# A change to a kernel

A Trainium2 kernel in Tile. Each change is traced through the code before it is run; then its result is given, and at the end why.

## The inputs

From the reference program:

~~~python
D_MODEL = 1024
BATCH = 1
SEQ = 256
DEPTH = 2
CHUNK = 64
EPS = 1e-6
POOL_WINDOWS = (2, 4, 8, 16)
POOL_GROUP = D_MODEL // 4
POOL_WIDTH = 4 * POOL_GROUP
SGU_LEN = 128
SGU_HEAD_DIM = 128
SGU_WIDTH = D_MODEL
SGU_HEADS = SGU_WIDTH // SGU_HEAD_DIM
GLA_HEADS = 4
GLA_KW = D_MODEL // 2
GLA_VW = D_MODEL
GLA_DK = GLA_KW // GLA_HEADS
GLA_DV = GLA_VW // GLA_HEADS
GLA_RANK = 16
GLA_TAU = 16.0
SB_HEAD_DIM = 128
SB_WIDTH = D_MODEL
SB_HEADS = SB_WIDTH // SB_HEAD_DIM
SB_QBLOCK = 128
EVEN_SIZES = (POOL_WIDTH, SGU_WIDTH, SGU_WIDTH, POOL_WIDTH + SGU_WIDTH)
ODD_SIZES = (GLA_KW, GLA_KW, GLA_VW, GLA_RANK, SB_WIDTH, SB_WIDTH, SB_WIDTH, GLA_VW + SB_WIDTH)
EVEN_IN = sum(EVEN_SIZES)
ODD_IN = sum(ODD_SIZES)
EVEN_MIX = POOL_WIDTH + SGU_WIDTH
ODD_MIX = GLA_VW + SB_WIDTH
N_EVEN = (DEPTH + 1) // 2
N_ODD = DEPTH // 2
DEPTH_2 = 1
HEAD_DIM = 64
ATTN_GROUPS = ((128, 1), (512, 4), (2048, 16))
N_GROUPS = len(ATTN_GROUPS)
ATTN_HEADS_PER_GROUP = 4
Q_BLOCK = 128
def setup_inputs(seed=0):
    out = dict(first_inputs(seed))
    for name, value in second_inputs(seed + 1).items():
        if name != "x":
            out[name + "_2"] = value
    return out
def setup_inputs(seed=0):
    import zlib
    import numpy as np
    out = dict(_drawn_inputs(seed))
    spreads = {}
    factors = {'pool_scale': 3.112,
     'sgu_norm_g': 7.547,
     'gla_gate_b': 7.145,
     'gla_norm_g': 6.054,
     'rwkv_k_k_2': 40.212,
     'rwkv_k_a_2': 3.747,
     'rwkv_ln_w_2': 4.226,
     'rwkv_ln_b_2': 4.034,
     'mix_post_norm_2': 4.131,
     'ffn_pre_norm_2': 12.21,
     'ffn_post_norm_2': 20.811,
     'ple_post_norm_2': 25.306}
    for name, (base, spread) in spreads.items():
        noise = np.random.default_rng([zlib.crc32(name.encode()), seed]).standard_normal(out[name].shape)
        drawn = base * np.exp(spread * noise) if base else spread * noise
        out[name] = __import__('jax').numpy.asarray(drawn.astype(out[name].dtype))
    for name, factor in factors.items():
        out[name] = (out[name] * factor).astype(out[name].dtype)
    return out
~~~

## The kernel

This version passes the check below. Parts that the changes do not touch are left out, as marked.

~~~python
import math
from contextlib import ExitStack, contextmanager
import numpy as np
import concourse.bass as bass
import concourse.tile as tile
from concourse import mybir
from concourse._compat import with_exitstack
F32 = mybir.dt.float32
F32R = mybir.dt.float32r
I32 = mybir.dt.int32
AF = mybir.ActivationFunctionType
ALU = mybir.AluOpType
PSUM = bass.MemoryType.PSUM
P = 128
T = 256
D = 1024
NK = D // P
CHUNK = 1024
# ... lines 19 to 25 stand in the diff
    ("pool_scale", 8), ("sgu_g", 8), ("gate_b", 4), ("gla_g", 8), ("final_g", 8),
    ("mix_pre", 8), ("mu_r", 4), ("mu_k", 4), ("mu_v", 4), ("mu_wa", 1), ("mu_g", 1),
    ("w0", 4), ("a0", 4), ("k_k", 4), ("k_a", 4), ("r_k", 4), ("ln_w", 4), ("ln_b", 4),
    ("mix_post", 8), ("ffn_pre", 8), ("ffn_post", 8),
]
VOFF = {}
_o = 0
for _n, _w in VECS:
    VOFF[_n] = (_o, _w)
    _o += _w
NVEC = _o
# ... lines 37 to 43 stand in the diff
for _g, _l in enumerate(CONSTS):
    _o = 0
    for _n, _w in _l:
        COFF[_n] = (_g, _o, _w)
        _o += _w
NCONST = [sum(w for _, w in l) for l in CONSTS]
def _names(prefix, n):
    return [prefix + str(i) for i in range(n)]
CHUNKS = sum((_names(p, n) for p, n in [
    ("ada0_", 24), ("ada1_", 24), ("even_v", 8), ("even_a", 8), ("even_u", 8), ("pool", 2),
    ("even_g", 16), ("even_o", 16), ("sq", 8), ("sk", 8), ("sv", 8), ("gq", 4), ("gk", 4), ("gv", 8),
    ("odd_g", 16), ("odd_o", 16), ("rr", 4), ("rk", 4), ("rv", 4), ("aq", 6), ("ak", 6), ("av", 6),
    ("gate", 16), ("attn_up", 2), ("rwkv_up", 4), ("w_out", 8), ("ff_in", 32), ("ff_out", 32),
    ("ple", 2), ("ple_g", 8),
]), [])
CIDX = {n: i for i, n in enumerate(CHUNKS)}
def _consts():
    p = np.arange(P)[:, None]
    f = np.arange(P)[None, :]
    z = {}
    z["ident"] = (p == f)
    z["ones"] = np.ones((P, P))
    z["negones"] = -np.ones((P, P))
    z["ntri"] = -(p >= f).astype(np.float64)
# ... lines 68 to 77 stand in the diff
        return [(d >= 0) & (d <= 128), (d >= 0) & (d % 4 == 0), (d >= 0) & (d % 16 == 0)]
    m1 = np.concatenate(valid(p + 128, np.arange(T)[None, :]), 1)
    z["attm"] = np.where(m1, 0.0, -1e30)
    inv = np.float32(10000.0) ** (-np.arange(0, 64, 2, dtype=np.float32) / np.float32(64))
    ang = np.arange(T, dtype=np.float32)[None, :] * inv.astype(np.float32)[np.arange(P) % 32][:, None]
    rope = np.concatenate([np.cos(ang), np.where(p % 64 < 32, -1.0, 1.0) * np.sin(ang)], 1)
    band = np.zeros((P, 4, 272))
    for g, w in enumerate((2, 4, 8, 16)):
        for a, t0, n, s0 in ((0, 0, 144, 0), (144, P, P, P)):
            d = t0 + np.arange(n)[None, :] - s0 - p
            count = np.minimum(t0 + np.arange(n) + 1, w)[None, :]
            band[:, g, a:a + n] = np.where((d >= 0) & (d < w), 1.0 / count, 0.0) - (d == 0)
    z["band"] = band.reshape(P, 4 * 272)
    z["glascan"] = np.tile((np.arange(T) % 64 != 0)[None, :], (P, 1))
    return [np.concatenate([np.asarray(z[n], np.float32).reshape(P, w) for n, w in l], 1)
            for l in CONSTS] + [rope.astype(np.float32)]
def _pack(inp):
    a = {k: np.asarray(v) for k, v in inp.items()}
    f32 = np.float32
    def col(v, w):
        v = v.reshape(-1)
        if v.size < w * P:
            v = np.concatenate([v, np.zeros(w * P - v.size, v.dtype)])
        return v.reshape(w, P).T
    mu = a["rwkv_mu_2"][0]
    vals = {
        "norm_g0": a["norm_g"][0], "norm_g1": a["norm_g"][1],
        "ada_b0": a["ada_b"][0], "ada_b1": a["ada_b"][1], "pool_scale": a["pool_scale"][0],
        "sgu_g": a["sgu_norm_g"][0], "gate_b": a["gla_gate_b"][0], "gla_g": a["gla_norm_g"][0],
        "final_g": a["final_g"], "mix_pre": a["mix_pre_norm_2"][0],
        "mu_r": mu[0:512], "mu_k": mu[512:1024], "mu_v": mu[1024:1536],
        "mu_wa": mu[1536:1600], "mu_g": mu[1600:1696],
        "w0": a["rwkv_w0_2"][0], "a0": a["rwkv_a0_2"][0], "k_k": a["rwkv_k_k_2"][0],
        "k_a": a["rwkv_k_a_2"][0], "r_k": a["rwkv_r_k_2"][0], "ln_w": a["rwkv_ln_w_2"][0],
        "ln_b": a["rwkv_ln_b_2"][0], "mix_post": a["mix_post_norm_2"][0],
        "ffn_pre": a["ffn_pre_norm_2"][0], "ffn_post": a["ffn_post_norm_2"][0],
    }
    vec = np.concatenate([col(vals[n], w) for n, w in VECS], 1)
    def rows(m, n):
        if m.shape[0] < n:
            m = np.concatenate([m, np.zeros((n - m.shape[0],) + m.shape[1:], m.dtype)])
        return m
    def kt(m):
        k = m.shape[0] // P
        return m.reshape(k, P, -1).transpose(1, 0, 2).reshape(P, -1)
    odd = a["odd_in_w"][0]
    win = a["w_in_2"][0]
    lora = np.concatenate([
        rows(np.concatenate([a["rwkv_w2_2"][0], a["rwkv_a2_2"][0]]), P),
        rows(a["rwkv_g2_2"][0], P),
    ], 1)
    mid = np.concatenate([kt(odd[:, 2048:2064]), kt(win[:, 3840:3904]), kt(win[:, 3904:4000])], 1)
    ch = {}
    def cols(name, m, n=P):
        for i in range(m.shape[1] // n):
            ch[name + str(i)] = kt(m[:, i * n:(i + 1) * n])
    def cols_k(name, m, n=P):
        r = CHUNK * P // n
        nb = m.shape[0] // r
        for i in range(m.shape[1] // n):
            for b in range(nb):
                ch[name + str(i * nb + b)] = kt(m[b * r:(b + 1) * r, i * n:(i + 1) * n])
    for l in range(2):
        for i in range(24):
            ch["ada%d_%d" % (l, i)] = a["ada_w"][l][:, i * P:(i + 1) * P].T
    ew = a["even_in_w"][0]
    cols_k("even_a", ew[:, 0:1024], T)
    cols("even_u", ew[:, 1024:2048])
    cols_k("even_v", ew[:, 2048:3072], 1024)
    cols("even_g", ew[:, 3072:5120])
# ... lines 148 to 173 left out
    wall = np.empty((len(CHUNKS), P, CHUNK), f32)
    for n, i in CIDX.items():
        wall[i] = ch[n]
    return {
        "wall": wall,
        "xt": kt(a["x"][0].T),
        "pt": kt(a["p_2"][0, 0].T),
# ... lines 181 to 196 left out
class Net:
    def __init__(self, ctx, tc, dram, out):
# ... lines 199 to 208 left out
        self.ps = pool("ps", 4, space=PSUM)
# ... lines 210 to 214 left out
        self.last = {}
# ... lines 216 to 218 left out
    def v(self, name, i=0, n=1, p0=0, p1=P):
        o, w = VOFF[name]
        return self.vec[p0:p1, o + i:o + i + n]
    def k(self, name):
        g, o, w = COFF[name]
        return self.cst[g][:, o:o + w]
# ... lines 225 to 227 left out
    def s1(self, name="s"):
        return self.s.tile([P, T], F32, tag="s", name=self.nm(name))
    def psum(self, n=512, name="ps"):
        return self.ps.tile([P, n], F32, tag="ps", name=self.nm(name))
    def pmisc(self, shape=(P, 512)):
        return self.pm.tile(list(shape), F32, tag="pm", name=self.nm("pm"))
    def m2(self, name="m", shape=(P, 512)):
        t = self.sp.tile([P, 512], F32, tag="m2", name=self.nm(name), bufs=28)
        return t if len(shape) == 2 else t.rearrange("p (a b) -> p a b", b=shape[-1])
    def b4(self, name="b", n=T):
        t = self.sp.tile([P, 1032], F32, tag="b4", name=self.nm(name), bufs=10)
        w = 1032 if n == P + 1 else 1024
        return t[:, 0:w].rearrange("p (a b) -> p a b", b=n)
    def tiny(self, n, dt=F32):
        return self.tp.tile([P, n], dt, tag="tiny%d" % n, name=self.nm("tn"))
    def mm(self, out, lhsT, rhs, start, stop):
        self.nc.tensor.matmul(out, lhsT, rhs, start=start, stop=stop)
    def o(self, ins):
        if self.pinned:
            self.tc.keep_in_program_order(ins)
        self.last[ins.ins.engine] = ins
    @contextmanager
    def behind(self):
        with ExitStack() as st:
            for ins in list(self.last.values()):
# ... lines 253 to 258 left out
    def tt(self, out, a, b, op=ALU.mult):
        self.o(self.nc.vector.tensor_tensor(out=out, in0=a, in1=b, op=op))
    def ts(self, out, a, s1, s2=None, op0=ALU.mult, op1=ALU.add):
# ... lines 262 to 267 left out
    def act(self, out, a, func=AF.Copy, **k):
        self.o(self.nc.scalar.activation(out=out, in_=a, func=func, **k))
    def dbg(self, name, ap):
        if DBG is not None and name in DBG:
# ... lines 272 to 293 left out
    def hl_tile(self, pool=None, tag="hl"):
        if pool == "m2":
            return self.sp.tile([P, 2, T], F32R, tag="m2", name=self.nm("mhl"), bufs=28)
# ... lines 297 to 302 left out
    def acc_T(self, acc, w, xs, m0, m1, k0=0, first=True, last=True):
        hi, lo = w
        n = len(xs)
        for k, x in enumerate(xs):
# ... lines 307 to 309 left out
            self.mm(acc, wl, x[:, 0, :], False, last and k == n - 1)
    def acc_tok(self, acc, w, xs, j, n0, n1, k0=0, first=True, last=True):
        hi, lo = w
        n = len(xs)
        js = slice(j * P, (j + 1) * P)
        for k, x in enumerate(xs):
# ... lines 316 to 318 left out
            self.mm(acc, x[:, 1, js], wh, False, last and k == n - 1)
    def gemm_T(self, prefix, n, xs, evac, first=0, order=None, pool=None):
        nb = len(xs) // NK
        order = order or list(range(nb))
        for i in range(first, first + n):
            acc = self.pmisc((P, T)) if pool is self.pm else self.psum(T, prefix)
            for b in order:
                w = self.weights(prefix + str(i * nb + b), NK)
                self.acc_T(acc, w, xs[b * NK:(b + 1) * NK], 0, P, first=b == order[0], last=b == order[-1])
            evac(i, acc)
            yield
    def lead(self, names, xs, evacs, pools=(None,) * 3):
        ws = [self.weights(n, NK, p) for n, p in zip(names, pools)]
        accs = [self.psum(T, n) for n in names]
        def rest():
            out = []
            for k, x in enumerate(xs):
                for w, acc in zip(ws, accs):
                    self.acc_T(acc, w, [x], 0, P, k0=k, first=k == 0, last=k == NK - 1)
# ... lines 338 to 342 left out
    def gemm_tok(self, prefix, n, xs, evac, first=0, pool=None):
        for i in range(first, first + n):
            accs = [self.pmisc((P, T)) if pool is self.pm else self.psum(T, prefix) for _ in range(2)]
            for b in range(2):
                w = self.weights(prefix + str(2 * i + b), 4)
                for j in range(2):
                    self.acc_tok(accs[j], w, xs[4 * b:4 * b + 4], j, 0, T, first=b == 0, last=b == 1)
# ... lines 350 to 353 left out
    def run(*gens):
        for g in gens:
            for _ in g:
                pass
    @staticmethod
    def mix(a, b, na=1, nb=1):
        live = [(a, na), (b, nb)]
        while live:
            for g, n in list(live):
                for _ in range(n):
# ... lines 364 to 369 left out
    def weave(a, b, num, den):
        n = 0
        for _ in a:
            n += num
            while n >= den:
                next(b, None)
                n -= den
            yield
        for _ in b:
            yield
    def rsqrt(self, src, n, mul, add, floor=None):
        x, y, t = self.tiny(n), self.tiny(n), self.tiny(n)
        if floor is None:
            self.ts(x, src, mul, add)
# ... lines 384 to 389 left out
        for _ in range(3):
            self.tt(t, y, y)
            self.tt(t, t, x)
            self.stt(y, t, 1.5, y, ALU.add, ALU.mult)
        return y
    def rsqrt_ln(self, src, mul=1.0 / D):
        x, y, t = self.tiny(2), self.tiny(2), self.tiny(2)
        self.act(t, src, AF.Ln, scale=mul, bias=self.eps)
        self.act(y, t, AF.Exp, scale=-0.5)
# ... lines 399 to 402 left out
        self.stt(y, t, 1.5, y, ALU.add, ALU.mult)
        return y
    def rsqrt_all(self, src, mul=1.0 / D):
        x, y, t = self.s1("nx"), self.s1("ny"), self.s1("nt")
        self.act(t, src, AF.Ln, scale=mul, bias=self.eps)
        self.act(y, t, AF.Exp, scale=-0.5)
# ... lines 409 to 412 left out
        self.stt(y, t, 1.5, y, ALU.add, ALU.mult)
        return y
    def all_sums(self, state):
        ps = self.pmisc((P, T))
# ... lines 417 to 420 left out
    def spread(self, y, n=2):
        diag = self.s1()
        for j in range(2):
            self.ts(diag[:, j * P:(j + 1) * P], self.k("ident"), y[:, j:j + 1])
        ps = self.pmisc((P, T))
        for j in range(2):
            js = slice(j * P, (j + 1) * P)
            self.mm(ps[:, js], self.k("ones"), diag[:, js], True, True)
        return ps
    def sq_add(self, state, src, scale=1.0):
        q = self.s1("sq")
        self.act(q, src, AF.Square, scale=scale)
        if state:
            s = self.s1("sqs")
            self.tt(s, state[0], q, ALU.add)
# ... lines 436 to 438 left out
    def col_sums(self, state):
        ps = self.pmisc((P, 2))
# ... lines 441 to 451 left out
    def ada_gate(self, l):
        self.tt(self.ada[:, l, 2, :], self.ada[:, l, 2, :], self.v("ada_b%d" % l, 16, 8), ALU.add)
# ... lines 454 to 458 left out
    def build(self):
# ... lines 460 to 474 left out
        self.x = [self.s1("x") for _ in range(NK)]
# ... lines 476 to 479 left out
        self.act(self.sc, cb, AF.Tanh, scale=0.5)
# ... lines 481 to 484 left out
        self.stt(self.sc, self.sc, 1.0, cb, ALU.add, ALU.mult)
        self.rbc = self.rsqrt_all(self.all_sums(state))
        for l in range(2):
            self.ts(self.b1[:, l, :], self.v("ada_b%d" % l, 8, 8), 1.0, None, op0=ALU.add)
# ... lines 489 to 492 left out
    def mod_consts(self, l, k, dst):
        self.stt(dst[:, 0:1], self.ada[:, l, 1, k:k + 1], self.b1[:, l, k:k + 1], self.v("norm_g%d" % l, k),
                 ALU.add, ALU.mult)
        self.tt(dst[:, 1:2], self.ada[:, l, 0, k:k + 1], self.v("ada_b%d" % l, k), ALU.add)
        return dst[:, 0:1], dst[:, 1:2]
    def modulate(self, l, k, x, rbc):
# ... lines 499 to 504 left out
        self.stt(t[:, 1, :], h, b, t[:, 0, :].bitcast(F32), ALU.add, ALU.subtract)
        return t
    def even(self):
# ... lines 508 to 511 left out
        vps = [self.psum(512) for _ in range(4)]
        hs = []
        for f in range(NK):
# ... lines 515 to 528 left out
            self.stt(t[:, 1, :], h, b, t[:, 0, :].bitcast(F32), ALU.add, ALU.subtract)
            hs.append(t)
            w = hi, lo
            for j in range(2):
                for half in range(2):
                    self.acc_tok(vps[2 * j + half], w, hs[f:f + 1], j, half * 512, half * 512 + 512,
                                 first=f == 0, last=f == NK - 1)
# ... lines 536 to 543 left out
        def spatial():
# ... lines 545 to 549 left out
            self.tt(s2, ss[:, 0:4:2], ss[:, 1:4:2], ALU.add)
            vr = self.rsqrt_ln(s2)
            vh = []
            for i in range(4):
                t = sp.tile([P, 512], F32, tag="vh", name=self.nm("vh"), bufs=4)
                self.act(t, vps[i], AF.Copy, scale=vr[:, i // 2:i // 2 + 1])
                vh.append(t)
            yield
            for h in range(8):
                ps = self.pmisc((P, 2, P))
# ... lines 560 to 563 left out
                self.stt(z.rearrange("p (n t) -> p n t", n=2), ps, self.v("sgu_g", h),
                         sbb[:, h:h + 1, :].to_broadcast([P, 2, P]), ALU.mult, ALU.add)
# ... lines 566 to 575 left out
        def means(g):
            ph[g] = []
            for m in range(2):
                ps = self.pmisc((P, T))
                ms = slice(m * P, (m + 1) * P)
# ... lines 581 to 586 left out
        def pooled(g):
            for m in range(2):
# ... lines 589 to 591 left out
                self.act(y, acc, AF.Copy, scale=self.v("pool_scale", 2 * g + m))
# ... lines 593 to 604 left out
        def prods():
            sg = spatial()
            for g, _ in enumerate(self.gemm_tok("even_a", 4, hs, ev_a, pool=self.pm)):
# ... lines 608 to 615 left out
            for i, _ in enumerate(self.gemm_T("even_u", 8, hs, ev_u)):
# ... lines 617 to 623 left out
            yield from self.gemm_T("even_g", 16, hs, ev_g)
            self.ada_gate(0)
            self.table("natural_log_exp_and_others")
            yield from self.gemm_T("even_o", 8, ys, ev_o)
        x1 = []
        state1 = []
        def ev_o(i, acc):
            t = self.s1("x1")
            self.stt(t, acc, self.ada[:, 0, 2, i:i + 1], self.x[i], ALU.mult, ALU.add)
# ... lines 633 to 639 left out
        self.run(self.weave(prods(), adas(), 1, 1))
# ... lines 641 to 645 left out
    def odd(self):
# ... lines 647 to 655 left out
        def ev_q(i, acc):
            t = self.s1("sq")
            self.act(t, acc, AF.Copy, scale=128.0 ** -0.5)
# ... lines 659 to 668 left out
        def heads(g):
            def one(h):
                yield from self.stick(qs[h], ks[h], [vs[g, j][:, (h % 2) * P:(h % 2 + 1) * P] for j in range(2)], od)
# ... lines 672 to 677 left out
        def proj(g):
            if g > 0:
                yield from self.gemm_T("sq", 2, hs, ev_q, first=2 * g)
            yield from self.gemm_T("sk", 2 if g else 1, hs, ev_k, first=2 * g if g else 1)
            yield from self.gemm_tok("sv", 1, hs, ev_v, first=g)
# ... lines 683 to 685 left out
        with self.behind():
            hs = rest()
# ... lines 688 to 690 left out
        gl = self.gla_in(hs)
# ... lines 692 to 700 left out
        def gates():
            yield from self.gemm_T("odd_g", 8, hs, ev_g, first=8)
        self.mix(self.gla(oc), gates(), 2, 1)
        self.mix(self.gemm_T("odd_g", 8, hs, ev_g), self.ada_gen(1, [(2, k) for k in range(NK)]), 1, 1)
# ... lines 705 to 713 left out
        def ev_o(i, acc):
            t = self.s1("x2")
            self.stt(t, acc, self.ada[:, 1, 2, i:i + 1], self.x[i], ALU.mult, ALU.add)
            u = self.hl_tile()
            self.act(u[:, 0, :], t, AF.Copy, scale=ug[:, i:i + 1])
# ... lines 719 to 722 left out
            self.act(q, t, AF.Square, scale=self.v("final_g", i))
            if s_b:
                s = self.s1("sqs2")
                self.tt(s, s_b[0], q, ALU.add)
# ... lines 727 to 744 left out
        ps = self.pmisc((P, 2))
        for j in range(2):
            self.mm(ps[:, j:j + 1], self.rbc[:, j * P:(j + 1) * P], self.k("ident")[:, 0:1], True, True)
# ... lines 748 to 751 left out
    def stick(self, q, k, v, out):
# ... lines 753 to 755 left out
        z = self.pmisc((P, L))
# ... lines 757 to 761 left out
        self.act(e, e, AF.Exp, scale=-1.0)
# ... lines 763 to 765 left out
        self.stt(n, z, 0.0, e, ALU.max, ALU.add)
# ... lines 767 to 775 left out
        o = self.pmisc((P, T))
# ... lines 777 to 787 left out
    def gla_in(self, hs):
# ... lines 789 to 793 left out
        gv = [sp.tile([P, 1024], F32, tag="gv", name=self.nm("gv"), bufs=2) for _ in range(2)]
        self.gl = gq, gk, gv
        acc = self.psum(T)
        self.acc_T(acc[0:16, :], self.weights_mid(0, 16), hs, 0, 16)
# ... lines 798 to 802 left out
        for i in range(NH):
# ... lines 804 to 806 left out
            self.ts(la[:, i, :], ps, b, 0.0, ALU.add, ALU.min)
            self.act(e[:, i, :], ps, AF.Abs, bias=b)
        yield
        ks = self.gemm_T("gk", 4, hs, lambda i, a: nc.vector.tensor_copy(gk[:, i, :], a))
        qs = self.gemm_T("gq", 4, hs, lambda i, a: self.act(gq[:, i, :], a, AF.Copy, scale=128.0 ** -0.5))
        for i in range(NH):
# ... lines 813 to 815 left out
            self.act(ei, ei, AF.Exp, scale=-1.0)
            self.act(ei, ei, AF.Ln, bias=1.0)
            self.tt(la[:, i, :], la[:, i, :], ei, ALU.subtract)
            nc.vector.tensor_tensor_scan(out=cum[:, i, :], data0=self.k("glascan"), data1=la[:, i, :],
                                         initial=0.0, op0=ALU.mult, op1=ALU.add)
            self.act(ei, cum[:, i, :], AF.Exp, scale=1.0 / 16)
            self.act(la[:, i, :], cum[:, i, :], AF.Exp, scale=-1.0 / 16)
# ... lines 823 to 827 left out
            self.tt(c4(cum[:, i, :]), c4(gk[:, i, :]), c4(ei)[:, :, 63:64].to_broadcast([P, 4, 64]))
        self.gl = gq, gk, gv, cum, e
        yield from self.gemm_tok("gv", 4, hs, lambda i, j, a: self.act(gv[j][:, i * T:(i + 1) * T], a))
    def gla(self, out):
# ... lines 832 to 835 left out
        last = ep.rearrange("p h (c t) -> p (h c) t", t=64)[:, :, 63:64]
        ket = [sp.tile([P, 512], F32, tag="ket", name=self.nm("ket"), bufs=2) for _ in range(2)]
        for j in range(2):
            ps = self.pmisc()
            for h in range(NH):
                nc.tensor.transpose(ps[:, h * P:(h + 1) * P], ke[:, h, j * P:(j + 1) * P], self.k("ident"))
            nc.vector.tensor_copy(ket[j], ps)
        att_ps = self.pmisc((P, 8, 64))
# ... lines 844 to 856 left out
        for h in range(NH):
            S = {}
            for c in range(3):
                j, q = c // 2, 64 * (c % 2)
                ps = self.pmisc((P, T))
# ... lines 862 to 865 left out
                else:
                    self.stt(s, S[c], last[:, 4 * h + c, :], ps, ALU.mult, ALU.add)
# ... lines 868 to 870 left out
            for u in range(2):
                o = self.pmisc((P, T))
                for j in range(2):
                    self.mm(o[:, j * P:(j + 1) * P], gv[j][:, h * T + u * P:h * T + (u + 1) * P],
                            att[:, 2 * h + j, :], True, False)
                    for c in range(max(1, 2 * j), 2 * j + 2):
                        cs = slice(64 * c, 64 * c + 64)
# ... lines 878 to 885 left out
            ps = self.pmisc((P, 2))
# ... lines 887 to 899 left out
    def block2(self):
# ... lines 901 to 916 left out
        def ev_gate(i, acc):
            t = self.s1("gt")
            self.tt(t, acc, self.rbc)
            self.act(t, t, AF.Tanh, scale=0.5)
            gates[i] = t
        fill = self.weave(self.attention(qkv, o_at), self.gemm_T("gate", 16, us, ev_gate), RA, RB)
        self.run(self.weave(self.rwkv(rw, o_rw), fill, RC, RD))
        ms, wa = [], None
        for i in range(8):
# ... lines 926 to 934 left out
            self.stt(a, gates[i], 1.0, pa, ALU.add, ALU.mult)
            b = self.s1("mb")
            self.stt(b, gates[8 + i], 1.0, pr, ALU.add, ALU.mult)
            self.tt(a, a, b, ALU.add)
            t = self.hl_tile()
            self.act(t[:, 0, :], a, AF.Copy, scale=0.5)
# ... lines 941 to 966 left out
        def mixed():
            bc = bcm
            for k in range(NK):
# ... lines 970 to 972 left out
                self.tt(h, t, self.h0[k], ALU.add)
                f = self.hl_tile()
                self.act(f[:, 0, :], h, AF.Copy, scale=self.v("ffn_pre", k))
# ... lines 976 to 988 left out
        self.run(self.weave(self.gemm_T("ff_in", 29, fs, ev_f, first=3), sums(), 1, 2))
# ... lines 990 to 1002 left out
        def after_ffn():
            for k in range(NK):
# ... lines 1005 to 1007 left out
                self.tt(h, t, h1[k], ALU.add)
# ... lines 1009 to 1015 left out
        def ev_p(i, j, acc):
            t = self.s1("pth")
            self.act(t, acc, AF.Tanh, scale=0.5)
            e = pe[j][:, i * T:(i + 1) * T]
            self.stt(e, t, 1.0, e, ALU.add, ALU.mult)
            self.act(t, e, AF.Square, scale=0.5, accum_out=ss[:, j, i:i + 1])
            self.tt(e, e, post[:, i * T:(i + 1) * T])
        ws = [[self.weights("ple_g%d" % (2 * i + b), 4, p) for b, p in enumerate(q)]
              for i, q in enumerate(((wx, wx), (wx, None)))]
        accs = [[self.psum(T, "ple_g") for _ in range(2)] for _ in range(2)]
# ... lines 1026 to 1031 left out
        with self.behind():
            for k, x in enumerate(after_ffn()):
                for i in range(2):
                    for j in range(2):
                        self.acc_tok(accs[i][j], ws[i][k // 4], [x], j, 0, T, k0=k % 4, first=k == 0,
                                     last=k == NK - 1)
# ... lines 1038 to 1042 left out
        def residual():
            for b in range(4):
                j, f = b % 2, b // 2
                ps = self.pmisc()
                for k in range(4):
                    nc.tensor.transpose(ps[:, k * P:(k + 1) * P], h2[4 * f + k][:, j * P:(j + 1) * P], self.k("ident"))
                self.act(h2t[j][:, 512 * f:512 * f + 512], ps)
                yield
        self.run(self.weave(self.gemm_tok("ple_g", 2, hhl, ev_p, first=2), residual(), 2, 1))
# ... lines 1052 to 1055 left out
        for f in range(2):
            for j in range(2):
                a = slice(512 * f, 512 * f + 512)
                o = h2t[j][:, a]
                self.stt(o, pe[j][:, a], r[:, j:j + 1], o, ALU.mult, ALU.add)
                (nc.sync if j else nc.scalar).dma_start(self.out_d[j * P:(j + 1) * P, a], o)
        st.close()
    def ple_in(self, fp):
        pt = fp.tile([P, 2, T], F32, tag="fhl", name="ptin")
        self.nc.sync.dma_start(pt, self.d["pt"].rearrange("p (k t) -> p k t", k=2))
        xs = [self.split(pt[:, k, :], fp, "fhl") for k in range(2)]
# ... lines 1067 to 1074 left out
    def rwkv_first(self):
        us = self.u_hl
        self.early = []
        for off, n in ((128, 64), (640, 96)):
            acc = self.psum(T)
            self.acc_T(acc[0:n, :], self.weights_mid(off, n), us, 0, n)
# ... lines 1081 to 1084 left out
    def rwkv_in(self, us, out):
# ... lines 1086 to 1089 left out
        def shifted(z, name, i, dst, n):
            d = self.s1("shd")
            j = VOFF[name][0] + i - o
            self.act(d[0:n], z[0:n, 1:T + 1], AF.Copy, scale=rest[0:n, j:j + 1])
            self.stt(dst, z[0:n, 0:T], self.v(name, i, p1=n), d[0:n], ALU.mult, ALU.add)
        def padded(acc, n):
            z = self.m2("shz")
# ... lines 1097 to 1104 left out
        for nme in "rkv":
            dst = self.b4("rw_" + nme)
# ... lines 1107 to 1109 left out
            if nme == "r":
                ev(0, self.early.pop(0))
                self.after_norm.close()
                yield from self.gemm_T("rr", 3, us, ev, first=1)
            else:
                yield from self.gemm_T("r" + nme, 4, us, ev)
    def rwkv_prep(self, x):
# ... lines 1117 to 1120 left out
        ident = self.k("ident")
        half = self.kp.tile([P, 16], F32, name="half")
        self.ts(half[:, 0:4], self.v("w0", 0, 4), 0.5)
        self.ts(half[:, 4:8], self.v("a0", 0, 4), 0.5)
        self.ts(half[:, 8:12], self.v("k_a", 0, 4), 0.5)
        self.ts(half[:, 12:16], self.v("k_a", 0, 4), -0.5, 1.0)
        wa, g = x["wa"], x["g"]
        self.act(wa[0:32, :], wa[0:32, :], AF.Tanh)
        tw, ta = self.b4("tw"), self.b4("ta")
        for i in range(4):
            fs = slice(i * P, (i + 1) * P)
            ps = self.pmisc((P, T))
            self.mm(ps, self.lora[0:32, 0, fs], wa[0:32, :], True, True)
            self.act(tw[:, i, :], ps, AF.Tanh, scale=0.5, bias=half[:, i:i + 1])
            ps = self.pmisc((P, T))
            self.mm(ps, self.lora[32:64, 0, fs], wa[32:64, :], True, True)
            self.act(ta[:, i, :], ps, AF.Tanh, scale=0.5, bias=half[:, 4 + i:5 + i])
        yield
        self.act(g[0:96, :], g[0:96, :], AF.Tanh, scale=0.5)
        self.ts(g[0:96, :], g[0:96, :], 0.5, 0.5)
        self.ts(tw, tw, 1.0, None, op0=ALU.add)
        L = self.b4("L", P + 1)
        nc.gpsimd.memset(L[:, :, 0:1], 0.0)
        for i in range(4):
            for c in range(2):
                nc.vector.tensor_tensor_scan(out=L[:, 2 * i + c, 1:P + 1], data0=self.k("ones"),
                                             data1=tw[:, i, c * P:(c + 1) * P], initial=0.0,
                                             op0=ALU.mult, op1=ALU.add)
        Em = self.b4("Em", P + 1)
        self.tt(Em, L, L[:, :, 64:65].to_broadcast([P, 8, P + 1]), ALU.subtract)
        Ep = L
        self.act(Ep, Em, AF.Exp, scale=-DECAY_C / 2)
        self.act(Em, Em, AF.Exp, scale=DECAY_C / 2)
        yield
        c8 = lambda t: t.rearrange("p i (c t) -> p (i c) t", c=2)
        kq = self.b4("kq")
        for i in range(4):
            self.act(kq[:, i, :], k[:, i, :], AF.Square, scale=self.v("k_k", i))
        cps = self.pmisc((P, 16))
        for c in range(2):
            for i in range(4):
                self.mm(cps[:, 8 * c + 2 * i:8 * c + 2 * i + 2], kq[:, i, c * P:(c + 1) * P], self.k("sel"),
                        True, True)
        rn = self.rsqrt(cps, 16, 1.0, 0.0, floor=1e-24)
        exf = kq.rearrange("p i t -> p (i t)")
        nc.vector.tensor_copy(exf.rearrange("p (a b) -> p a b", b=64), rn.unsqueeze(2).to_broadcast([P, 16, 64]))
        yield
        kk = self.b4("kk")
        for i in range(4):
            ps = self.pmisc((P, T))
            for c in range(2):
                nc.tensor.transpose(ps[:, c * P:(c + 1) * P], exf[:, c * 512 + i * P:c * 512 + (i + 1) * P], ident)
            self.stt(kk[:, i, :], k[:, i, :], self.v("k_k", i), ps)
        bv = self.b4("bv")
        for i in range(4):
            f = self.s1("fk")
            self.ts(f, ta[:, i, :], half[:, 8 + i:9 + i], half[:, 12 + i:13 + i])
            self.tt(k[:, i, :], k[:, i, :], f)
            self.stt(f, r[:, i, :], self.v("r_k", i), k[:, i, :])
            ps = self.pmisc((P, T))
            self.mm(ps, self.k("bd"), f, True, True)
            self.tt(bv[:, i, :], ps, v[:, i, :])
            yield
        R = self.b4("R")
        self.tt(c8(R), c8(r), Ep[:, :, 1:P + 1])
        yield
        self.ts(ta, ta, -0.5, -0.5)
        B = ta
        self.tt(B, ta, kk)
        self.tt(c8(B), c8(B), Em[:, :, 1:P + 1])
        yield
        A = kk
        self.tt(c8(A), c8(kk), Ep[:, :, 0:P])
        K = k
        self.tt(c8(K), c8(k), Em[:, :, 1:P + 1])
        fac = self.tiny(4)
        self.tt(fac, Ep[:, 0:8:2, P:P + 1].rearrange("p a b -> p (a b)"),
                Em[:, 1:8:2, 0:1].rearrange("p a b -> p (a b)"))
        def to_tok(src, c):
            ps = self.pmisc()
            for i in range(4):
                nc.tensor.transpose(ps[:, i * P:(i + 1) * P], src[:, i, c * P:(c + 1) * P], ident)
            t = self.m2("tok")
            self.act(t, ps)
            return t
        V = [to_tok(v, c) for c in range(2)]
        Bt, Kt = to_tok(B, 0), to_tok(K, 0)
        x["prep"] = A, R, B, K, V, Bt, Kt, bv, g, fac
        yield
    def rwkv(self, x, outs):
        sp, nc = self.sp, self.nc
        A, R, B, K, V, Bt, Kt, bv, g, fac = x["prep"]
        ident = self.k("ident")
        self.stage = "rwlev"
        bcast = lambda m: m.unsqueeze(1).to_broadcast([P, 4, P])
        strict = bcast(self.k("armask")[:, 0:P])
        causal = bcast(self.k("armask")[:, P:2 * P])
        def gram(X, Y, c, hh, mask):
            q, cs = slice(64 * hh, 64 * hh + 64), slice(c * P, (c + 1) * P)
            ps = self.pmisc((P, 4, P))
            for i in range(4):
                self.mm(ps[:, i, :], X[q, i, cs], Y[q, i, cs], True, True)
            t = self.m2("G", (P, 4, P))
# ... lines 1224 to 1231 stand in the diff
        for n, gr in enumerate(groups):
            G[gr] = gram(B, A, *gr, strict)
            nc.sync.dma_start(gd[n, 0:P * 512].rearrange("(p x) -> p x", x=512), G[gr].rearrange("p a b -> p (a b)"))
            yield
        src = gd.rearrange("n (b x) -> (n b) x", x=PITCH)[:, 0:16 * 512].rearrange("b (r i c) -> b r i c", i=4, c=P)
        for i in range(4):
            nc.sync.dma_start(bl[32 * i:32 * i + 32], src[:, :, i, 0:16])
        for _ in range(NY1):
            yield
        for t in range(1, 15):
            w = self.sp.tile([P, 56], F32, tag="fs", name=self.nm("fs"), bufs=2)
            w = w[:, 0:t * (15 - t)].rearrange("p (a b) -> p a b", a=t)
            shape = [P, t, 15 - t]
            self.tt(w, bl[:, 0:t, t:t + 1].to_broadcast(shape), bl[:, t:t + 1, t + 1:16].to_broadcast(shape))
            self.tt(bl[:, 0:t, t + 1:16], bl[:, 0:t, t + 1:16], w, ALU.add)
        self.tt(bl, bl, self.k("eye16").rearrange("p (a b) -> p a b", a=16), ALU.add)
# ... lines 1248 to 1293 stand in the diff
        heads = [(h, h // 2, h % 2, slice(64 * h, 64 * h + 64), slice(64 * (h % 2), 64 * (h % 2) + 64))
                 for h in range(8)]
        for c in range(2):
            cs = slice(c * P, (c + 1) * P)
            ak = [gram(K, A, c, hh, strict) for hh in range(2)]
            rb = [gram(B, R, c, hh, causal) for hh in range(2)]
            rk = [gram(K, R, c, hh, causal) for hh in range(2)]
            yield
            ps = self.pmisc()
            for h, i, hh, hs, q in heads:
                if c and hh == 0:
                    self.mm(ps[:, i * P:(i + 1) * P], A[:, i, cs], S0[:, i, :], True, False)
                self.mm(ps[:, hs], ak[hh][:, i, :], V[c][:, hs], c == 0, c == 0 or hh == 1)
            R0 = self.m2("R0")
            self.act(R0, ps)
# ... lines 1309 to 1315 stand in the diff
            ps = self.pmisc()
            for h, i, hh, hs, q in heads:
                if c and hh == 0:
                    self.mm(ps[:, i * P:(i + 1) * P], R[:, i, cs], S0[:, i, :], True, False)
                self.mm(ps[:, hs], rb[hh][:, i, :], U[:, hs], c == 0, False)
                self.mm(ps[:, hs], rk[hh][:, i, :], V[c][:, hs], False, c == 0 or hh == 1)
            if c == 0:
                pst = self.pmisc((P, 4, 64))
                for h, i, hh, hs, q in heads:
                    self.mm(pst[q, i, :], Bt[:, hs], U[:, hs], True, False)
                    self.mm(pst[q, i, :], Kt[:, hs], V[0][:, hs], False, True)
                S0 = self.m2("S0", (P, 4, P))
                nc.gpsimd.memset(S0, 0.0)
                for q in (0, 64):
                    qs = slice(q, q + 64)
                    self.tt(S0[qs, :, qs], pst[qs], fac[qs].unsqueeze(2).to_broadcast([64, 4, 64]))
            yield
            Y = self.m2("Y", (P, 8, 64))
            self.act(Y.rearrange("p h d -> p (h d)"), ps)
            mu = self.tiny(8)
            nc.vector.reduce_sum(out=mu, in_=Y, axis=mybir.AxisListType.X)
            self.ts(mu, mu, 1.0 / 64)
            self.tt(Y, Y, mu.unsqueeze(2).to_broadcast([P, 8, 64]), ALU.subtract)
            sq = self.m2("Ysq", (P, 8, 64))
            self.act(sq, Y, AF.Square)
            va = self.tiny(8)
            nc.vector.reduce_sum(out=va, in_=sq, axis=mybir.AxisListType.X)
            rs = self.rsqrt(va, 8, 1.0 / 64, GN_EPS)
            self.tt(Y, Y, rs.unsqueeze(2).to_broadcast([P, 8, 64]))
            ys.append(Y.rearrange("p h d -> p (h d)"))
            yield
        for i in range(4):
            ps = self.pmisc((P, T))
            for c in range(2):
                nc.tensor.transpose(ps[:, c * P:(c + 1) * P], ys[c][:, i * P:(i + 1) * P], ident)
            t = sp.tile([P, T], F32, tag="ot", name=self.nm("orw"), bufs=2)
            self.act(t, ps, AF.Identity, scale=self.v("ln_w", i), bias=self.v("ln_b", i))
            self.tt(t, t, bv[:, i, :], ALU.add)
            pg = self.pmisc((P, T))
            self.mm(pg, self.lora[0:96, 1, i * P:(i + 1) * P], g[0:96, :], True, True)
            self.tt(t, t, pg)
# ... lines 1357 to 1362 stand in the diff
        ident = self.k("ident")
        cr = self.s1("cosr")
        sr = self.s1("sinr")
        nc.scalar.dma_start(cr, self.d["rope"][:, 0:T])
        nc.scalar.dma_start(sr, self.d["rope"][:, T:2 * T])
        self.tt(cr, cr, self.rbc)
        self.tt(sr, sr, self.rbc)
        rot = {}
        def rope(pre):
            raw = {}
            def ev(i, acc):
                if i % 2 == 0:
                    raw[i // 2] = self.m2("raw", (P, 2, T))
                t = raw[i // 2]
                self.act(t[:, i % 2, :], acc)
                if i % 2:
                    sw = self.m2("swp", (P, 2, T))
                    for a in range(4):
                        b = a ^ 1
                        nc.gpsimd.dma_start(sw[32 * a:32 * a + 32], t[32 * b:32 * b + 32])
                    o = self.m2("rot", (P, 2, T))
                    bc = lambda m: m.unsqueeze(1).to_broadcast([P, 2, T])
                    self.tt(o, t, bc(cr))
                    self.tt(sw, sw, bc(sr))
                    self.tt(o, o, sw, ALU.add)
                    rot[pre, i // 2] = o
            yield from self.gemm_T(pre, 6, us, ev)
        yield from rope("aq")
        yield from rope("ak")
        va = [self.b4("va").rearrange("p a b -> p (a b)")[:, 0:768] for _ in range(2)]
        yield from self.gemm_tok("av", 3, us,
                                 lambda i, j, a: self.act(va[j][:, i * T:(i + 1) * T], a, AF.Copy,
                                                          scale=self.r_u[:, j:j + 1]))
        out["qkv"] = rot, va
    def attention(self, x, outs):
        sp, nc = self.sp, self.nc
        rot, va = x["qkv"]
        ident = self.k("ident")
        osb = []
        for j in range(2):
            n = P * (j + 1)
            o_ps = self.pmisc((P, T))
            rden = self.kp.tile([P, 4], F32, name=self.nm("rden"))
            for h in range(4):
                q = slice(64 * (h % 2), 64 * (h % 2) + 64)
                s = self.b4("sc").rearrange("p a b -> p (a b)")[:, 0:3 * n]
                mx = self.tiny(3)
                for g in range(3):
                    ps = self.pmisc((P, n))
                    self.mm(ps, rot["aq", g][q, h // 2, j * P:(j + 1) * P], rot["ak", g][q, h // 2, 0:n], True, True)
                    nc.vector.tensor_tensor_reduce(
                        out=s[:, g * n:(g + 1) * n], in0=ps, in1=self.k("attm")[:, g * T + T - n:(g + 1) * T],
                        scale=1.0, scalar=-3e38, op0=ALU.add, op1=ALU.max, accum_out=mx[:, g:g + 1])
                nb = self.tiny(1)
                nc.vector.reduce_max(out=nb, in_=mx, axis=mybir.AxisListType.X)
                self.ts(nb, nb, -0.125)
                den = self.tiny(1)
                self.act(s, s, AF.Exp, scale=0.125, bias=nb, accum_out=den)
                nc.vector.reciprocal(rden[:, h:h + 1], den)
                yield
                nblk = 3 * (j + 1)
                pts = []
                for b0 in range(0, nblk, 4):
                    nb_ = min(4, nblk - b0)
                    ps = self.pmisc((P, 4, P))
                    for b in range(nb_):
                        nc.tensor.transpose(ps[:, b, :], s[:, (b0 + b) * P:(b0 + b + 1) * P], ident)
                    pt = self.m2("aPT", (P, 4, P))
                    self.act(pt[:, 0:nb_, :], ps[:, 0:nb_, :])
                    pts += [pt[:, b, :] for b in range(nb_)]
# ... lines 1433 to 1438 left out
            self.tt(o, o_ps.rearrange("p (h d) -> p h d", h=4), rden.unsqueeze(2).to_broadcast([P, 4, 64]))
            osb.append(o.rearrange("p h d -> p (h d)"))
        for i in range(2):
            ps = self.pmisc((P, T))
            for j in range(2):
                nc.tensor.transpose(ps[:, j * P:(j + 1) * P], osb[j][:, i * P:(i + 1) * P], ident)
# ... lines 1445 to 1447 left out
            outs.append(self.split(t, "m2"))
# ... lines 1449 to 1452 left out
_INS = ["wall", "xt", "pt", "vec", "c", "ple_post", "gate_w", "lora", "mid", "sguw", "sgub", "cst0", "cst1", "cst2", "cst3", "rope"]
def kernel(**inputs):
    import concourse.bacc as _bacc
    import concourse.tile as _tile
    from concourse.bass_utils import run_bass_kernel_spmd as _run
# ... lines 1458 to 1460 left out
    for name in _INS:
        a = np.ascontiguousarray(packed[name])
        arrays[f"in_{name}_dram"] = a
        args.append(nc.dram_tensor(f"in_{name}_dram", a.shape, mybir.dt.from_np(a.dtype), kind="ExternalInput").ap())
# ... lines 1465 to 1469 left out
~~~

## The check

Each version is built for the chip and then run in the instruction-level simulator with its race detector on. The run must end, and the outputs must be finite and agree with the reference within bounds. A version can fail by a data race, a semaphore race, a deadlock, NaN or inf, wrong values, a read of memory that it has not written, or a refusal by the build. The simulator fills memory that was never written with NaN and refuses most reads of bytes that still belong to an earlier tile. Tile gives a tile its slot at its first write; tiles of one tag take their slots in the order in which the code first writes them, while other ready work may be reordered; a deadlock over slots is found when the kernel is built. The race detector takes semaphore waits and drains, with what follows from them, as order. Queue order serves between TensorE's matmuls and transposes, except in the row-tile case below; on another engine it does not order a compute instruction's write after an earlier compute instruction's read, whatever the distance. It also counts as data races, when nothing orders them, two engines on one PSUM bank and 32-partition quadrant, reads included; two matmuls from different row tiles of one tiling mode into one bank and quadrant; and two Pool instructions in which different Q7 cores both read or both write the same 16 partitions, the cores being counted from each operand's start partition. A wait on an engine's compute instruction covers its earlier compute instructions. Most reads of SBUF or PSUM bytes last written under another tensor's name are refused, padding included.

## Change 1, to the kernel above

~~~diff
--- before.py
+++ after.py
@@ -19,7 +19,6 @@
 EPS = 1e-6
 GN_EPS = 64e-5
 DECAY_C = math.exp(-0.5)
-LEVELS = (16, 32, 64)
 PITCH = 16 * 512 + 16
 VECS = [
     ("norm_g0", 8), ("norm_g1", 8), ("ada_b0", 24), ("ada_b1", 24),
@@ -37,7 +36,7 @@
 CONSTS = (
     [("ident", 128), ("ones", 128)],
     [("negones", 128), ("ntri", 128), ("glascan", 256), ("glamask", 512)],
-    [("bd", 128), ("sel", 2), ("armask", 256), ("blk", 8), ("eye16", 256), ("lev", 128 * len(LEVELS)), ("attm", 768)],
+    [("bd", 128), ("sel", 2), ("armask", 256), ("blk", 2), ("eye16", 256), ("attm", 768)],
     [("band", 4 * 272)],
 )
 COFF = {}
@@ -68,10 +67,8 @@
     z["bd"] = (p // 64 == f // 64)
     z["sel"] = (p // 64 == np.arange(2)[None, :])
     z["armask"] = np.concatenate([p < f, p <= f], 1)
-    z["blk"] = p // 16 == np.arange(8)[None, :]
+    z["blk"] = p % 32 // 16 == np.arange(2)[None, :]
     z["eye16"] = np.tile(np.eye(16).reshape(1, 256), (P, 1))
-    z["lev"] = np.concatenate(
-        [(p // (2 * b) == f // (2 * b)) & (p % (2 * b) >= b) & (f % (2 * b) < b) for b in LEVELS], 1)
     z["glamask"] = np.tile((p % 64) <= np.arange(64)[None, :], (1, 8))
     def valid(t, s):
         d = t - s
@@ -1224,8 +1221,9 @@
             self.tt(t, ps, mask)
             return t
         groups = [(c, hh) for c in range(2) for hh in range(2)]
-        lev = self.k("lev").rearrange("p (l n) -> p l n", l=len(LEVELS))
-        G, TT, TN = {}, {}, {}
+        G, TT = {}, [self.b4("TT", P) for _ in range(2)]
+        for t in TT:
+            nc.gpsimd.memset(t, 0.0)
         gd = self.dr.tile([4, 8 * PITCH], F32, name="gd")
         td = self.dr.tile([32, 16, 64], F32, name="td")
         bl = self.sp.tile([P, 16, 16], F32, name="bl")
@@ -1248,46 +1246,11 @@
         for i in range(4):
             nc.sync.dma_start(td[:, :, 16 * i:16 * i + 16], bl[32 * i:32 * i + 32])
         yield
-        tb = self.m2("tb", (P, 4, P))[:, :, 0:64]
+        tb = self.s1("tb").rearrange("p (g x) -> p g x", g=4)
         nc.sync.dma_start(tb, td.rearrange("(g b) r x -> (b r) g x", g=4))
         for _ in range(NY2):
             yield
-        for n, gr in enumerate(groups):
-            TT[gr] = self.m2("TT", (P, 4, P))
-            shape = [P, 4, 8, 16]
-            self.tt(TT[gr].rearrange("p i (b c) -> p i b c", c=16),
-                    tb[:, n, :].rearrange("p (i c) -> p i c", c=16).unsqueeze(2).to_broadcast(shape),
-                    self.k("blk").unsqueeze(1).unsqueeze(3).to_broadcast(shape))
-            ps = self.pmisc((P, 4, P))
-            for i in range(4):
-                nc.tensor.transpose(ps[:, i, :], TT[gr][:, i, :], ident)
-            TN[gr] = self.m2("TN", (P, 4, P))
-            self.act(TN[gr], ps)
-            yield
-        for l in range(len(LEVELS)):
-            last = l == len(LEVELS) - 1
-            p1s = {}
-            for gr in groups:
-                ps = self.pmisc((P, 4, P))
-                for i in range(4):
-                    self.mm(ps[:, i, :], G[gr][:, i, :], TN[gr][:, i, :], True, True)
-                p1s[gr] = self.m2("P1", (P, 4, P))
-                self.tt(p1s[gr], ps, bcast(lev[:, l, :]))
-                yield
-            for gr in groups:
-                p1 = p1s[gr]
-                pn = self.pmisc((P, 4, P))
-                if not last:
-                    for i in range(4):
-                        self.mm(pn[:, i, :], TT[gr][:, i, :], p1[:, i, :], True, True)
-                    self.tt(TN[gr], TN[gr], pn, ALU.add)
-                    pt = self.pmisc((P, 4, P))
-                else:
-                    pt = pn
-                for i in range(4):
-                    self.mm(pt[:, i, :], p1[:, i, :], TT[gr][:, i, :], True, True)
-                self.tt(TT[gr], TT[gr], pt, ALU.add)
-                yield
+        yield from self.weave(self.inverse(0, G, tb, TT[0]), self.inverse(1, G, tb, TT[1]), 1, 1)
         self.stage = "rwch"
         S0 = None
         ys = []
@@ -1309,7 +1272,7 @@
             yield
             ps = self.pmisc()
             for h, i, hh, hs, q in heads:
-                self.mm(ps[:, hs], TT[c, hh][:, i, :], R0[:, hs], True, True)
+                self.mm(ps[:, hs], TT[c][:, 4 * hh + i, :], R0[:, hs], True, True)
             U = self.m2("U")
             self.act(U, ps)
             yield
@@ -1357,6 +1320,68 @@
             self.dbg("orw_%d" % i, t)
             outs.append(self.split(t, "m2"))
             yield
+    def inverse(self, c, G, tb, full):
+        nc = self.nc
+        M = [(4 * hh + i, G[c, hh][:, i, :]) for i in range(4) for hh in range(2)]
+        half = self.k("blk")
+        tile_ = lambda n, w: self.s1(n)[:, 0:8 * w].rearrange("p (m c) -> p m c", m=8)
+        q = lambda b, n=32: slice(b, b + n)
+        tt, tn = tile_("tt", 32), tile_("tn", 32)
+        self.tt(tt.rearrange("p m (a c) -> p m a c", a=2),
+                tb[:, 2 * c:2 * c + 2, :].rearrange("p g (i c) -> p (g i) c", c=16).unsqueeze(2).to_broadcast([P, 8, 2, 16]),
+                half.unsqueeze(1).unsqueeze(3).to_broadcast([P, 8, 2, 16]))
+        flat = lambda t: t.rearrange("p m c -> p (m c)")
+        nc.vector.transpose(flat(tn), flat(tt))
+        yield
+        ps = self.pmisc((P, 8, 16))
+        for m, g in M:
+            for b in range(0, P, 32):
+                self.mm(ps[q(b), m, :], g[q(b), q(b)], tn[q(b), m, 0:16], True, True)
+        p1 = tile_("P1", 16)
+        self.act(p1, ps, AF.Copy, scale=half[:, 1:2])
+        yield
+        ps = self.pmisc((P, 8, 16))
+        for m, g in M:
+            for b in range(0, P, 32):
+                self.mm(ps[q(b), m, :], tt[q(b), m, :], p1[q(b), m, :], True, True)
+        self.tt(tn[:, :, 0:16], tn[:, :, 0:16], ps, ALU.add)
+        tt = tile_("tt", 32)
+        nc.vector.transpose(flat(tt), flat(tn))
+        yield
+        ps = self.pmisc((P, 8, 32))
+        for m, g in M:
+            for b in (0, 64):
+                self.mm(ps[q(b + 32), m, :], g[q(b), q(b + 32)], tn[q(b), m, :], True, True)
+        p1 = tile_("P1", 32)
+        self.act(p1[q(32)], ps[q(32)])
+        nc.vector.tensor_copy(p1[q(96)], ps[q(96)])
+        for b in range(0, P, 32):
+            self.act(full[q(b), :, q(b)], tt[q(b)])
+        low = self.m2("low", (P, 8, 64))
+        nc.gpsimd.memset(low[q(0), :, 32:64], 0.0)
+        for b in (0, 32):
+            self.act(low[q(b), :, q(b)], tn[q(b)])
+        yield
+        ps = self.pmisc((P, 8, 32))
+        for m, g in M:
+            self.mm(ps[q(32), m, :], tt[q(32), m, :], p1[q(32), m, :], True, True)
+            for b in (0, 64):
+                self.mm(ps[q(b), m, :], p1[q(b + 32), m, :], tt[q(b + 32), m, :], True, True)
+        nc.vector.tensor_copy(low[q(32), :, 0:32], ps[q(32)])
+        for b in (0, 64):
+            self.act(full[q(b), :, q(b + 32)], ps[q(b)])
+        yield
+        ps = self.pmisc((P, 8, 64))
+        for m, g in M:
+            self.mm(ps[64:P, m, :], g[0:64, 64:P], low[0:64, m, :], True, True)
+        p1 = self.m2("P1", (P, 8, 64))
+        self.act(p1[64:P], ps[64:P])
+        yield
+        ps = self.pmisc((P, 8, 64))
+        for m, g in M:
+            self.mm(ps[0:64, m, :], p1[64:P, m, :], full[64:P, m, 64:P], True, True)
+        nc.vector.tensor_copy(full[0:64, :, 64:P], ps[0:64])
+        yield
     def attention_in(self, us, out):
         self.stage = "att"
         sp, nc = self.sp, self.nc
~~~

### Trace

1. The diff, hunk by hunk.
- `LEVELS` and the constant `lev` go; `blk` shrinks from 8 to 2 columns and becomes `p % 32 // 16 == arange(2)`.
- `TT` becomes two `b4("TT", P)` tiles, view [P, 8, 128], zeroed by `nc.gpsimd.memset`; `TN` goes.
- `tb` moves from tag `m2` to tag `s`, view [P, 4, 64].
- The level loop is replaced by a weave of `inverse(0, ...)` and `inverse(1, ...)`.
- The `U` matmul reads `TT[c][:, 4 * hh + i, :]`.
- New `inverse`: `pmisc` tiles [P,8,16] twice, [P,8,32] twice, [P,8,64] twice; `s` tiles tt, tn, P1; `m2` tiles low, P1; VectorE transposes; 32- and 64-row matmuls.

2. Constants. `blk` has width 2 in `CONSTS` and `z["blk"]` is [128, 2]. `attm` moves but is reached through `COFF`. Consistent.

3. `tb`. `s1` is [P, 256]; `g=4` gives [P, 4, 64], which matches `(b r) g x` = [128, 4, 64]. The DMA writes the whole tile before `inverse` reads it. `tb[:, 2c:2c+2, :]` regrouped as `(g i)`: g steps 64, i steps 16 four times, so the merge is contiguous, and m = 4·hh + i. That agrees with `M` and with the new `U` index.

4. First stage of `inverse`. `tt` viewed [P, 8, 2, 16] is written whole: partition p keeps its 16×16 block in half a = p%32//16, so each 32-partition group holds a block-diagonal 32×32 matrix. `nc.vector.transpose(flat(tn), flat(tt))` works on [128, 256]; the Trainium skill, "VectorE: DVE Perf Modes", says the VectorE transpose handles independent 32×32 blocks, which is what is wanted here. Both SBUF inputs of the `tt` op start at partition 0. All 256 columns of `tn` are written.

5. First matmul loop. `ps = self.pmisc((P, 8, 16))` is 512 B per partition, inside one bank. The loop is `self.mm(ps[q(b), m, :], g[q(b), q(b)], tn[q(b), m, 0:16], True, True)`. By hand:
- m=0, b=0: operands at partitions 0–31, output partitions 0–31, tile (0,0).
- b=32: tile (32,32); b=64: tile (64,64); b=96: tile (96,96).
- m=4, b=0: tile (0,0) again, columns 64–79; last trip m=7, b=96, columns 112–127.

Do two row tiles write one quadrant? Quadrant b/32 is always written from row tile b, so queue order serves. Every matmul has start and stop set and nothing accumulates, so clearing the bits costs nothing. The lines do not show whether `matmul` accepts start partition 96 without further arguments; that is a build risk, not a shown fault.

6. Values of the first level. The product is G^T·TN on columns 0:16, and `scale=half[:, 1:2]` keeps rows 16–31 of each group, the old mask `p%32 >= 16, f%32 < 16`. `ps` was written on all 128 partitions and 128 columns, so the ScalarE read is covered. The second loop, with `tt[q(b), m, :]` as a 32×32 stationary operand, again uses the diagonal tiles only. One VectorE op reads that bank and adds into `tn[:, :, 0:16]`; the new `tt` is its transpose. This matches the old update.

7. Third loop: `self.mm(ps[q(b + 32), m, :], g[q(b), q(b + 32)], tn[q(b), m, :], True, True)`. With b=0 the tile is (0,32) and writes quadrant 1; with b=64 it is (64,96) and writes quadrant 3. One row tile per quadrant. The readers are `self.act(p1[q(32)], ps[q(32)])` on ScalarE, quadrant 1, and `tensor_copy(p1[q(96)], ps[q(96)])` on VectorE, quadrant 3. Different quadrants, so no bank conflict. Partitions 0–31 and 64–95 of `p1` stay unwritten; step 9 tests whether they are read.

8. `full` and `low`. `full` is zeroed on GpSimd, then ScalarE writes the four diagonal blocks; Tile orders the write after the memset. `low`: the memset covers partitions 0–31, columns 32:64; ScalarE writes (0–31, 0:32) and (32–63, 32:64); step 9's copy fills (32–63, 0:32). So `low[0:64]` is fully written before it is read. The two `TT` memsets start at partition 0 on different tiles, and the `low` memsets both start at partition 0, so the same Q7 cores own the same partitions.

9. Fourth loop, `ps = self.pmisc((P, 8, 32))`, 1 KiB, one bank. Trip m=0:
- `mm(ps[q(32), m, :], tt[q(32), m, :], p1[q(32), m, :])`: row tile 32, output quadrant 1.
- b=0: `mm(ps[q(0)], p1[q(32)], tt[q(32)])`: row tile 32, output quadrant 0.
- b=64: `mm(ps[q(64)], p1[q(96)], tt[q(96)])`: row tile 96, output quadrant 2.

Each quadrant has one row tile on every trip through m=7, and `p1` is read only at partitions 32–63 and 96–127, both written. The readers: VectorE takes quadrant 1; ScalarE takes quadrants 0 and 2. No quadrant is shared by two engines. The ScalarE copy moves partitions b to b, so no partition shift occurs.

10. Does an earlier tile in the same bank collide? The two `inverse` generators and `attention` rotate through tag `pm`. A new tile's first matmul may come from another row tile than the previous owner's, but it takes the slot only after the release, which depends on all accessors, including the reader that waited for the earlier matmuls. That chain of waits orders them.

11. Last level. `ps = self.pmisc((P, 8, 64))` is 2 KiB, one bank. `mm(ps[64:P, m, :], g[0:64, 64:P], low[0:64, m, :])` is always tile (0,64), and ScalarE reads the written partitions 64–127. Then `mm(ps[0:64, m, :], p1[64:P, m, :], full[64:P, m, 64:P])` is always tile (64,0). Its moving operand holds diagonal blocks at 64 and 96, the block (64, 96) from step 9, and zeros from the memset at (96, 64). With T upper triangular, T12 = T11·G12·T22; `p1` = G12^T·T11^T, and `p1`^T·T22 gives T12. The old code added into zeros there, so a copy is equivalent. The lower-left half of `full` stays zero by the memset.

12. Slots. Tag `b4` has `bufs=10`. Live during `rwkv`: A (kk), R, B (ta), K, bv, five; two `va` for the woven `attention`, seven; two `TT`, nine; one `sc` at a time, ten. Ep, Em, r, v, kq and tw have their last reads in `rwkv_prep`. `fac` is a tiny tile. The allocation of `g` is left out; `shifted` and `padded` do not show it as `b4`. If it is not, each `sc` waits for the previous `sc`, whose release needs transposes into `pm` that do not depend on `TT` being freed. The size of tag `s`, which gains `tb` and up to about eight short-lived tiles beside 16 gates, is left out too. Tag `m2` loses 13 tiles and gains 4.

13. Weighing. No printed line shows a race, an unwritten read or a wrong value. The riskiest new accesses are the mixed tiles of step 9, closed by `ps[q(b), m, :]` taking each quadrant from one row tile and one reader engine. The remaining risks are possible rather than certain: a slot deadlock on `b4` or `s`, then a refusal of the tiles at partition 96. The version is expected to pass.

Verdict before the run: it passes the check (chance of passing: 62 in 100).

### Result

The version passed the check.

## Why change 1 passed

A near version failed with a data race:

~~~text
PsumBankConflict: PSUM bank conflict (core 0): PE WRITE(rwlev_pm_1367_7486) and the earlier PE WRITE(rwlev_pm_1367_7486) both use PSUM bank 5, partitions 64-95, and nothing orders them: the earlier instruction is PE instruction #4456 and engine PE is only synchronized with PE instructions through #4431. PSUM collision: two Tensor Engine matmuls from different row tiles (stationary operands at SBUF partitions 0 and 32, tiling mode 32x64) write the same PSUM bank quadrant (partitions 64-127 and 64-127) without ordering. The PE array runs different row tiles of one tiling mode concurrently; on trn2 this is NRT error 1004 (PSUM_COLLISION) at 4 or more fp32 columns per matmul and silently wrong s [cut]
~~~

From that version to this one:

~~~diff
--- before.py
+++ after.py
@@ -1358,4 +1358,8 @@
         for b in range(0, P, 32):
             self.act(full[q(b), :, q(b)], tt[q(b)])
+        low = self.m2("low", (P, 8, 64))
+        nc.gpsimd.memset(low[q(0), :, 32:64], 0.0)
+        for b in (0, 32):
+            self.act(low[q(b), :, q(b)], tn[q(b)])
         yield
         ps = self.pmisc((P, 8, 32))
@@ -1364,6 +1368,5 @@
             for b in (0, 64):
                 self.mm(ps[q(b), m, :], p1[q(b + 32), m, :], tt[q(b + 32), m, :], True, True)
-        off = tile_("off", 32)
-        nc.vector.tensor_copy(off[q(32)], ps[q(32)])
+        nc.vector.tensor_copy(low[q(32), :, 0:32], ps[q(32)])
         for b in (0, 64):
             self.act(full[q(b), :, q(b + 32)], ps[q(b)])
@@ -1371,8 +1374,5 @@
         ps = self.pmisc((P, 8, 64))
         for m, g in M:
-            o = ps[q(64, 64), m, :]
-            self.mm(o[:, 0:32], g[q(0), 64:P], tn[q(0), m, :], True, False)
-            self.mm(o[:, 0:32], g[q(32), 64:P], off[q(32), m, :], False, True)
-            self.mm(o[:, 32:64], g[q(32), 64:P], tn[q(32), m, :], True, True)
+            self.mm(ps[64:P, m, :], g[0:64, 64:P], low[0:64, m, :], True, True)
         p1 = self.m2("P1", (P, 8, 64))
         self.act(p1[64:P], ps[64:P])
~~~

The last level of `inverse` was the place most open to a fault. There a 64-row contraction writes PSUM partitions 64–127 of a [P, 8, 64] tile, which is 2 KiB, one bank. The deciding rule is in the message and in the Trainium skill, "PSUM — Partial Sum Buffer": matmuls from different row tiles of one tiling mode run concurrently and must not write one bank and quadrant without a wait or an explicit drain. Queue order does not separate them.

The near version split the contraction in two. `g[q(0), 64:P]` and `g[q(32), 64:P]` were stationary operands at partitions 0 and 32, each 32×64, and both wrote `o = ps[q(64, 64), m, :]`. That matches the message's operand partitions, tiling mode and output range. The message names the tile but not the lines, so the exact pair is likely the first two matmuls into `o[:, 0:32]`.

The passing version first assembles `low[0:64]` in SBUF from the memset, two ScalarE copies and `tensor_copy(low[q(32), :, 0:32], ps[q(32)])`. It then issues only `self.mm(ps[64:P, m, :], g[0:64, 64:P], low[0:64, m, :], True, True)`. All 8 matmuls into that tile come from one row tile, so queue order suffices. In the 32×32 loops each quadrant likewise receives one row tile. Behaviour on the chip: not run.

The trace in hindsight. Step 11 decided it: `g[0:64, 64:P]` keeps every write to partitions 64–127 in one row tile, and step 8 showed `low[0:64]` fully written. Step 13 named step 9's tiles as riskiest, while the near version broke at step 11's matmul. Step 12 is false in "`m2` loses 13 tiles": the removed code allocated tb 1, TT 4, TN 4 and P1 3×4 = 12, so 21 tiles; 13 counts the P1 tiles of one level only. Step 12 rested on left-out lines (the allocation of `g`, the size of tag `s`), and step 5 left start partition 96 open. The pass settles both for the build and simulator: no slot deadlock, no refusal.

To carry over. When a change splits matmuls into 32- or 64-row tiles, list for each PSUM bank and quadrant the start partitions of the stationary operands that write it. Two different row tiles of one tiling mode in one bank and quadrant, with no wait or explicit drain between them, collide, even at disjoint columns or inside one accumulation group.
